# A change to a kernel

A Trainium2 kernel in Tile. Each change is traced through the code before it is run; then its result is given, and at the end why.

## The inputs

From the reference program:

~~~python
D_MODEL = 1024
BATCH = 1
SEQ = 256
DEPTH = 2
PLE_DIM = 256
HEAD_DIM = 128
MIX_WIDTH = D_MODEL
N_HEADS_A = MIX_WIDTH // (2 * HEAD_DIM)
A_QK_DIM = HEAD_DIM // 2
A_V_DIM = HEAD_DIM
N_HEADS_B = MIX_WIDTH // (2 * HEAD_DIM)
N_HEADS_C = MIX_WIDTH // HEAD_DIM
ROPE_THETA = 500000.0
ROPE_FRACTION = 4
QBLK = 128
DILATED_PATTERNS = ((128, 1), (512, 4), (2048, 16))
FORGET_BIAS_INIT = 2.0
RMS_EPS = 1e-6
N_EVEN = (DEPTH + 1) // 2
N_ODD = DEPTH // 2
A_QK_WIDTH = N_HEADS_A * 2 * A_QK_DIM
A_V_WIDTH = N_HEADS_A * A_V_DIM
B_WIDTH = N_HEADS_B * HEAD_DIM
EVEN_IN = 2 * A_QK_WIDTH + A_V_WIDTH + 3 * B_WIDTH + N_HEADS_B + MIX_WIDTH
ODD_IN = 4 * MIX_WIDTH
GRID_W = 64
CTX_LEN = 256
HEAD_DIM_2 = 64
A_HEADS = (D_MODEL // HEAD_DIM_2) // 2
A_KV_HEADS = 2
A_WIDTH = A_HEADS * HEAD_DIM_2
B_HEADS = (D_MODEL // HEAD_DIM_2) // 2
B_WIDTH_2 = B_HEADS * HEAD_DIM_2
DECAY_LORA = 64
ICLR_LORA = 64
GATE_LORA = 128
C_HEADS = D_MODEL // HEAD_DIM_2
C_KV_HEADS = 4
def setup_inputs(seed=0):
    out = dict(first_inputs(seed))
    for name, value in second_inputs(seed + 1).items():
        if name != "x":
            out[name + "_2"] = value
    return out
def setup_inputs(seed=0):
    import zlib
    import numpy as np
    out = dict(_drawn_inputs(seed))
    spreads = {}
    factors = {'norm_g': 4.308,
     'b_forget': 64.0,
     'qn_a': 8.0,
     'kn_a': 8.0,
     'qn_b': 8.0,
     'kn_b': 8.0,
     'lam_q1': 8.0,
     'lam_q2': 2.767,
     'subln_g': 8.0,
     'qn_c': 8.0,
     'kn_c': 8.0,
     'b_mod_2': 11.476,
     'q_gain_2': 64.0,
     'k_gain_2': 64.0,
     'rwkv_w2_2': 5.659,
     'rwkv_a0_2': 3.381,
     'rwkv_a2_2': 2.744,
     'rwkv_k_k_2': 64.0,
     'rwkv_k_a_2': 59.576,
     'rwkv_gn_w_2': 64.0,
     'rwkv_gn_b_2': 64.0,
     'sink_2': 177.449,
     'ctx_2': 5.187,
     'c_ctx_2': 5.608,
     'ffn_in_2': 4.73,
     'ffn_out_2': 4.756,
     'rwkv_r_k_2': 8.0,
     'odd_w_in_2': 8.0,
     'odd_w_out_2': 8.0}
    for name, (base, spread) in spreads.items():
        noise = np.random.default_rng([zlib.crc32(name.encode()), seed]).standard_normal(out[name].shape)
        drawn = base * np.exp(spread * noise) if base else spread * noise
        out[name] = __import__('jax').numpy.asarray(drawn.astype(out[name].dtype))
    for name, factor in factors.items():
        out[name] = (out[name] * factor).astype(out[name].dtype)
    return out
~~~

## The kernel

This version passes the check below. Parts that the changes do not touch are left out, as marked.

~~~python
import functools
import itertools
import math
from contextlib import ExitStack
import numpy as np
import concourse.bass as bass
import concourse.tile as tile
from concourse import mybir
from concourse._compat import with_exitstack
F32 = mybir.dt.float32
F32R = mybir.dt.float32r
AF = mybir.ActivationFunctionType
ALU = mybir.AluOpType
AX = mybir.AxisListType
PSUM = bass.MemoryType.PSUM
NEG = -1.0e30
# ... lines 17 to 23 stand in the diff
RW = 2
PRE = 1
WARM = 0
EN = 3
KT = 0
KB = 3
KS = 2
ORDER = (0, 0, 1) * 40
# ... lines 32 to 41 left out
def kernel_body(ctx: ExitStack, tc: tile.TileContext, A: dict, out: bass.AP, taps=None):
    nc = tc.nc
    V, S, E = nc.vector, nc.scalar, nc.tensor
    taps = taps or {}
    cpool = ctx.enter_context(tc.tile_pool(name="cpool", bufs=1))
    sm = ctx.enter_context(tc.tile_pool(name="sm", bufs=3))
    uid = [0]
    def nm(s):
        uid[0] += 1
        return f"{s}_{uid[0]}"
    psum, pstack = {}, []
    def open_psum(**conf):
        cm = tc.tile_pool(name=nm("pp"), bufs=1, space=PSUM)
        pool = cm.__enter__()
        pstack.append(cm)
        for tag, n in conf.items():
            psum[tag] = (pool, n)
    def close_psum():
        pstack.pop().__exit__(None, None, None)
    def pst(tag):
        pool, n = psum[tag]
        return pool.tile([128, 512], F32, tag=tag, name=nm(tag), bufs=n)
# ... lines 64 to 66 left out
    def const(name, pool=cpool, tag=None, queue=nc.sync):
        src = A[name]
        t = pool.tile(list(src.shape), F32, tag=tag or name, name=nm(name))
        queue.dma_start(out=t, in_=src)
        return t
# ... lines 72 to 78 left out
        V.tensor_tensor(out=lo, in0=src, in1=r32(hi), op=ALU.subtract)
    def wraw(src):
        raw = wpool[1].tile([128, 1024], F32, tag="wraw", name=nm("raw"), bufs=4)
        nc.sync.dma_start(out=raw[:, :src.shape[-1]], in_=src)
        return raw
    def wload(src, whole=False, raw=None):
        n = src.shape[-1]
        wp = wpool[1]
        raw = wraw(src) if raw is None else raw
        hi = wp.tile([128, 1024], F32R, tag="whi", name=nm("whi"), bufs=3)
# ... lines 89 to 92 left out
        E.matmul(out=ps, lhsT=ah, rhs=bh, start=first, stop=False)
        E.matmul(out=ps, lhsT=ah, rhs=bl, start=False, stop=False)
        E.matmul(out=ps, lhsT=al, rhs=bh, start=False, stop=last)
    def tt(o, a, b, op):
        V.tensor_tensor(out=o, in0=a, in1=b, op=op)
    def ts(o, a, s1, s2=None, op0=ALU.mult, op1=ALU.add):
        if s2 is None:
            V.tensor_scalar(out=o, in0=a, scalar1=s1, scalar2=None, op0=op0)
        else:
            V.tensor_scalar(out=o, in0=a, scalar1=s1, scalar2=s2, op0=op0, op1=op1)
    def stt(o, a, s, b, op0, op1):
        V.scalar_tensor_tensor(out=o, in0=a, scalar=s, in1=b, op0=op0, op1=op1)
# ... lines 105 to 109 left out
        V.reciprocal(out=r, in_=s)
# ... lines 111 to 117 left out
    def bc(ap, n):
        return ap.unsqueeze(2).to_broadcast([ap.shape[0], ap.shape[1], n])
# ... lines 120 to 133 left out
    def open_half(i, width=512):
# ... lines 135 to 138 left out
        for lst, tag in ((xh, "xh"), (xl, "xl")):
            t = pool.tile([128, 4, width], F32R, tag=tag, name=nm(tag))
            xb[i].append(t)
# ... lines 142 to 144 left out
    def close_half(i):
        halves.pop(i).__exit__(None, None, None)
    wpool = [None] * 5
    def open_w():
        wpool[0] = tc.tile_pool(name=nm("wp"), bufs=1, side="right")
        wpool[1] = wpool[0].__enter__()
    def close_w():
        wpool[0].__exit__(None, None, None)
    def open_wm(bufs=4):
        wpool[4] = bufs
        wpool[2] = tc.tile_pool(name=nm("wm"), bufs=1, side="right")
        wpool[3] = wpool[2].__enter__()
    def close_wm():
        wpool[2].__exit__(None, None, None)
# ... lines 159 to 162 left out
    raws = []
    for k in range(0, 8, 2):
        nc.sync.dma_start(out=xres[:, k:k + 2, 0:256], in_=A["xT"][:, k:k + 2])
        if len(raws) < RW:
            raws.append(wraw(A["w_in_even"][4, k // 2]))
# ... lines 168 to 173 stand in the diff
            E.transpose(ps[:, j * 128:(j + 1) * 128], s, ident)
        copy(dst, ps[:, :len(srcs) * 128])
    def acopy(d, s):
        S.copy(out=d, in_=s)
    def vcopy(d, s):
        V.tensor_copy(out=d, in_=s)
    def sumsq(wk, cols):
        n = cols.stop - cols.start
        acc = wk.tile([128, n], F32, tag="acc", name=nm("acc"), bufs=2)
        for k in range(8):
            if k == 0:
                S.activation(out=acc[:, :n], in_=xres[:, 0, cols], func=AF.Square)
            else:
                sq = wk.tile([128, n], F32, tag="sq", name=nm("sq"), bufs=2)
                S.activation(out=sq[:, :n], in_=xres[:, k, cols], func=AF.Square)
                tt(acc[:, :n], acc[:, :n], sq[:, :n], ALU.add)
        ps = pst("sc")
        for t in range(n // 128):
            E.matmul(out=ps[:, t:t + 1], lhsT=acc[:, t * 128:(t + 1) * 128], rhs=ones[:, 0:1], start=True, stop=True)
# ... lines 193 to 236 stand in the diff
    rate = list(FT)
    def fill(n=1):
        for _ in range(n):
            next(stream[0], None)
    def weave(*gens):
        live = [[iter(g), n] for g, n in gens]
# ... lines 243 to 248 left out
    def merge(order, *gens):
        for i in order:
            next(gens[i], None)
            yield
        for g in gens:
            yield from g
    def drain():
        for _ in stream[0]:
            pass
    def rope_tables(pool, half):
        dim = half * 2
        inv = const(f"inv{half}", pool)
        posi = pool.tile([128, 2], mybir.dt.int32, tag="posi", name=nm("posi"))
        nc.sync.dma_start(out=posi, in_=A["positions"])
        pos = pool.tile([128, 2], F32, tag="pos", name=nm("pos"))
        vcopy(pos, posi)
        res = []
        for t in range(2):
            ang = pool.tile([128, half], F32, tag=f"ang{half}", name=nm("ang"), bufs=2)
            ts(ang, inv, pos[:, t:t + 1])
            both = []
            for shift, add in ((0.25, math.pi / 2), (0.0, 0.0)):
                n = pool.tile([128, half], F32, tag=f"rn{half}", name=nm("rn"), bufs=2)
                r = pool.tile([128, half], F32, tag=f"rr{half}", name=nm("rr"), bufs=2)
                ts(n, ang, 1.0 / (2 * math.pi), shift)
                ts(n, n, 12582912.0, op0=ALU.add)
                ts(n, n, 12582912.0, op0=ALU.subtract)
# ... lines 276 to 284 left out
                o = pool.tile([128, half], F32, tag=f"sc{half}{add > 0}", name=nm("sc"), bufs=2)
# ... lines 286 to 289 left out
    def gain_tables(pool, gain, cs, half):
        d = gain.shape[-1]
        res = []
        for t in range(2):
            cos, sin = cs[t]
            C = pool.tile([128, d], F32, tag=nm("C"), name=nm("C"))
# ... lines 296 to 329 left out
    def qk_heads(wk, ps, rstd, G, rope, gain, post, dst):
# ... lines 331 to 336 left out
        ss, rs = small(G, "ss"), small(G, "rs")
        V.tensor_reduce(out=ss, in_=sq.rearrange("p (g d) -> p g d", g=G), axis=AX.X, op=ALU.add)
# ... lines 339 to 343 left out
        if rope is not None:
            C, Z = rope
# ... lines 346 to 390 left out
        V.tensor_tensor_reduce(out=s[:, :n], in0=ps, in1=bias, scale=-1.0, scalar=3.0e38, op0=ALU.add, op1=ALU.min, accum_out=m)
        S.activation(out=p[:, :n], in_=s[:, :n], func=AF.Exp, bias=m, scale=-1.0, accum_out=z)
        return p, z
    def pv(wk, p, n, vt, c, o):
        nk = n // 128
        pt = wk.tile([128, 256], F32, tag="pt", name=nm("pt"), bufs=3)
        ps = pst("tr")
# ... lines 398 to 404 left out
    def even_layer(l):
        with tc.tile_pool(name=nm("ev"), bufs=1) as pk, tc.tile_pool(name=nm("evw"), bufs=2) as wk:
# ... lines 407 to 535 left out
    def odd_layer(l):
        with tc.tile_pool(name=nm("od"), bufs=1) as pk, tc.tile_pool(name=nm("odw"), bufs=2) as wk:
# ... lines 538 to 576 left out
    def ple(l, en=None):
        with tc.tile_pool(name=nm("pl"), bufs=1) as pk, tc.tile_pool(name=nm("plw"), bufs=2) as wk:
# ... lines 579 to 608 left out
    class Entry:
        def __init__(self, l, i, T, tags=("sc", "sc", "sc", "sc"), ahead=True):
# ... lines 611 to 613 left out
            self.acc = self.tile("acc", 512)
# ... lines 615 to 621 left out
        def tile(self, tag, n, bufs=1):
            return (self.left or self.wk).tile([128, n], F32, tag=tag, name=nm(tag), bufs=bufs)
        def raw(self, k, vs):
# ... lines 625 to 650 left out
        def spread(self, copy=True, t0=0, n=None):
# ... lines 652 to 657 left out
            if copy:
                self.rb = self.tile("rbs", 512)
                acopy(self.rb[:, :self.T], ps[:, :self.T])
        def norm(self, k):
            m, i, T = mods[self.l], self.i, self.T
            x, y = self.tile("nx", 512, 2), self.tile("ny", 512, 2)
            tt(x[:, :T], xres[:, k, :T], (self.ps if k < EN else self.rb)[:, :T], ALU.mult)
            for v in range(T // 256):
                c = slice(v * 256, v * 256 + 256)
                S.activation(out=y[:, c], in_=x[:, c], func=AF.Identity, scale=m[:, i + 1, k, v:v + 1], bias=m[:, i, k, v:v + 1])
            split(xh[k][:, :T], xl[k][:, :T], y[:, :T])
        def norm_half(self, k, v):
            m, i, c = mods[self.l], self.i, slice(v * 256, v * 256 + 256)
            y, b = self.tile("ny", 256, 3), m[:, i, k, v:v + 1]
            stt(y, xres[:, k, c], m[:, i + 1, k, v:v + 1], self.ps[:, 0:256], ALU.mult, ALU.mult)
            S.activation(out=xh[k][:, c], in_=y, func=AF.Identity, bias=b)
            stt(xl[k][:, c], y, b, r32(xh[k][:, c]), ALU.add, ALU.subtract)
        def products(self, ws):
            T = self.T
            pss = [pst("mm")[:, :T] for _ in ws]
            for k in range(8):
                f = slice(k * 128, (k + 1) * 128)
                for ps, (hi, lo, raw) in zip(pss, ws):
# ... lines 681 to 683 left out
                if k == KB:
                    ps = pst(self.tags[1])
                    for n, w in enumerate(ws):
                        for g in range(8):
                            a = g % 4 * 32
                            E.matmul(out=ps[a:a + 32, n * 128:(n + 1) * 128], lhsT=self.bz[:, g], rhs=w[2][:, g * 128:(g + 1) * 128],
                                     start=g < 4, stop=g > 3)
                    row = self.tile("row", 384)
                    acopy(row[:, :128 * len(ws)], ps[:, :128 * len(ws)])
                if k == KS:
                    self.spread()
            ps = pst(self.tags[3])
            for n in range(len(ws)):
                E.matmul(out=ps[:, 2 * n:2 * n + 2], lhsT=row[:, n * 128:(n + 1) * 128], rhs=msel[:, 0:2], start=True, stop=True)
            self.add = small(6, "bs")
            vcopy(self.add[:, :2 * len(ws)], ps[:, :2 * len(ws)])
# ... lines 700 to 707 stand in the diff
    ple(0)
    tap("h2", xres[:, :, 0:256])
    odd_layer(1)
    tap("h3", xres[:, :, 0:256])
    drain()
    for k in range(8):
        nc.sync.dma_start(out=xres[:, k, 256:512], in_=A["ctxT"][:, k])
# ... lines 715 to 718 left out
    def resid(l, i, T):
        m = mods[l]
        def ev(k, ps):
            for v in range(T // 256):
                c = slice(v * 256, v * 256 + 256)
                stt(xres[:, k, c], ps[:, c], m[:, i, k, v:v + 1], xres[:, k, c], ALU.mult, ALU.add)
        return ev
    def also(ev, en, n=8):
        def both(k, ps):
# ... lines 728 to 730 left out
            elif not en.ahead:
                en.square(k, slice(0, en.T))
            elif k < n:
                en.raw(k, tuple(range(en.T // 256)))
            if en.store is not None:
                nc.sync.dma_start(out=en.store[:, k], in_=xres[:, k])
# ... lines 737 to 742 stand in the diff
                if part == 0:
                    cm = tc.tile_pool(name=nm("ffe"), bufs=1)
                    en.left = cm.__enter__()
                    ws = [wload(A["ffn_in"][l, s, u // 2, u % 2], True) for u in range(2 if T == 512 else 3)]
# ... lines 747 to 753 left out
                    for v in range(T // 256):
                        c = slice(v * 256, v * 256 + 256)
                        S.activation(out=g[:, c], in_=g[:, c], func=AF.Silu, bias=en.add[:, v:v + 1])
                        stt(g[:, c], up[:, c], en.add[:, 2 + v:3 + v], g[:, c], ALU.add, ALU.mult)
# ... lines 758 to 764 left out
                for j in range(1 - min(part, 1), nf):
                    pss = []
                    first = gate1 if part == 0 and j == 1 else None
                    for u in range(2):
                        if u == 0 and first is not None:
                            continue
                        hi, lo = wload(A["ffn_in"][l, s, f0 + j, u])
                        fill(fills[2])
                        ps = pst("mm")
                        for k in range(8):
                            w = slice(k * 128, (k + 1) * 128)
                            mm3(ps[:, :T], hi[:, w], lo[:, w], xh[k][:, :T], xl[k][:, :T], k == 0, k == 7)
                        pss.append(ps)
# ... lines 778 to 785 left out
                if part == 2 and nxt:
                    drain()
# ... lines 788 to 794 left out
    def head_norm(wk, x, G, post):
        sq = wk.tile([128, 512], F32, tag="qsq", name=nm("qsq"), bufs=1)
        S.activation(out=sq[:, :G * 64], in_=x, func=AF.Square)
        ss, rs = small(G, "ss"), small(G, "rs")
        V.tensor_reduce(out=ss, in_=sq[:, :G * 64].rearrange("p (g d) -> p g d", g=G), axis=AX.X, op=ALU.add)
# ... lines 800 to 812 left out
    def gqa(get, units, store, sink=None, mask=None, tags=("sc", "tr", "po")):
        for q, kv, nk, qS, K, vt in units:
            N = nk * 128
            if True:
                den, nmx, rz = (small(4, c) for c in ("den", "nmx", "rz"))
                pt = get("gpt")[:, :4 * N].rearrange("p (j a q) -> p j a q", j=nk, a=4)
# ... lines 819 to 873 left out
    def halves_of(wk, y, G, dup, dst):
# ... lines 875 to 885 left out
        for i in range(0, n, 4):
            transpose4(dst[:, i:i + 4], [r32(yy[:, i + j].rearrange("p a d -> p (a d)")) for j in range(4)],
                       lambda o, s: (acopy if i else vcopy)(o, s.rearrange("p (j t) -> p j t", j=4)))
    def even_mixer(l, en):
        T = 512
        close_psum()
        with tc.tile_pool(name=nm("em"), bufs=1) as pk, tc.tile_pool(name=nm("rf"), bufs=2) as fp, \
                tc.tile_pool(name=nm("emd"), bufs=1, space=bass.MemoryType.DRAM) as dp:
            open_psum(fr=1, wm=1)
            open_psum(mm=3, sc=1, tr=1, gg=1)
            def dram(name, *shape):
                return dp.tile([128, *shape], F32, tag=name, name=name)
            D = dict(q=dram("qd", 4, 8, 128), k=dram("kd", 4, 512), vv=dram("vvd", 4, 128), o=dram("oTd", 8, 512), g=dram("gd", 4, 512), x=en.store, f=dram("fd", 12, 512), lo=dram("lod", 3, 512), v=dram("vd", 4, 512))
            rc = const("rcols", pk)
            C = {n: const(n, pk) for n in ("rwkv_w2", "rwkv_a2", "rtri", "gmask", "tmask", "eye2", "sgn")}
            a0 = const("rwkv_a0", pk)
            C["ha0"] = pk.tile([128, 2, 4], F32, tag="ha0", name="ha0")
            ts(C["ha0"], a0, 0.5)
            C["kah"] = pk.tile([128, 2, 4], F32, tag="kah", name="kah")
            ts(C["kah"][:, 0], rc[:, 1], 0.5)
            ts(C["kah"][:, 1], rc[:, 1], -0.5, 1.0)
            bon = pk.tile([128, 4, 8], F32, tag="bon", name="bon")
            order = []
            for i, (t0, t1) in enumerate(((2, 3), (0, 1))):
                order += [dict(d=d, t=t, u=u, i=i) for u, (d, t) in enumerate(((0, t0), (1, t1), (0, t1), (1, t0)))]
            dq = [dp.tile([64, 1040], F32, tag=f"dq{n}", name=nm("dq")) for n in range(NS)]
            dy = [dp.tile([64, 1040], F32, tag=f"dy{n}", name=nm("dy")) for n in range(NS)]
# ... lines 913 to 919 stand in the diff
            ts(c0, c0, -1.0, 1.0)
            def shift(j, x, f):
                S.activation(out=f, in_=x, func=AF.Copy, scale=c0[:, j:j + 1])
                f2, x2 = f.rearrange("p (s t) -> p s t", s=2), x.rearrange("p (s t) -> p s t", s=2)
                stt(f2[:, :, 1:256], x2[:, :, 0:255], mu[:, 0, j:j + 1], f2[:, :, 1:256], ALU.mult, ALU.add)
                stt(f2[:, :, 0:255], x2[:, :, 1:256], mu[:, 1, j:j + 1], f2[:, :, 0:255], ALU.mult, ALU.add)
                return f
            def low(j, f):
                if j != 1:
                    S.activation(out=f, in_=f, func=AF.Tanh if j == 0 else AF.Sigmoid)
                nc.sync.dma_start(out=D["lo"][:, j], in_=f)
            with tc.tile_pool(name=nm("emn"), bufs=1) as wk:
                en.left = wk
                pss = en.products([wload(A["even_r"][12 + j], True) for j in range(2)])
                for k in range(EN):
                    en.norm(k)
                for j in range(2):
                    z, f = en.tile("fu", 512), en.tile("fg", 512, 2)
                    tt(z, pss[j], en.rb, ALU.mult)
                    for v in range(2):
                        c = slice(v * 256, v * 256 + 256)
                        ts(z[:, c], z[:, c], en.add[:, 2 * j + v:2 * j + v + 1], op0=ALU.add)
# ... lines 942 to 944 left out
                pre = {14: wload(A["even_r"][14]), 4: wload(A["even_r"][4])} if GA[0][0] == "l" else {}
                prek = [wload(A["even_kv"][g]) for g in range(2)] if GA[0][0] == "k" else ()
                preq = [wload(A["even_q"][0])] if GA[1][0] == "q" else ()
            en.close()
            close_wm()
            close_x()
            held = [tc.tile_pool(name=nm("ru"), bufs=2), tc.tile_pool(name=nm("rs"), bufs=1)]
            C["up"], C["us"] = [held[0].__enter__(), None], held[1].__enter__()
            with tc.tile_pool(name=nm("ga"), bufs=1) as ga, tc.tile_pool(name=nm("emw"), bufs=2) as wk:
                zt = ga.tile([128, 260], F32, tag="zt", name="zt")
                V.memset(zt, 0.0)
# ... lines 956 to 976 left out
                def do_k(_):
                    pss = proj_tok(A["even_kv"], 4, 256, 4, pre=prek)
                    for t in range(4):
# ... lines 980 to 983 left out
                        rs = head_norm(wk, x, 2, None)
# ... lines 985 to 993 left out
                def do_q(_):
                    pss = proj_tok(A["even_q"], 4, pre=preq)
                    for t in range(4):
# ... lines 997 to 999 left out
                        rs = head_norm(wk, x, 8, 0.125)
# ... lines 1001 to 1009 left out
                def shifted(j):
                    hi, lo = pre.pop(j, None) or wload(A["even_r"][j])
                    ps = pst("mm")
                    for k in range(8):
                        w = slice(k * 128, (k + 1) * 128)
# ... lines 1015 to 1018 left out
                def do_r(f):
# ... lines 1020 to 1024 left out
                    stt(rk, rf, rc[:, 2, f:f + 1], kf, ALU.mult, ALU.mult)
                    ps = pst("fr")
                    for i, x in enumerate((sq, rk)):
                        for t in range(4):
                            c = 8 * i + 2 * t
                            E.matmul(out=ps[:, c:c + 2], lhsT=x[:, t * 128:(t + 1) * 128], rhs=hsel, start=True, stop=True)
                    vcopy(bon[:, :, 2 * f:2 * f + 2], ps[:, 8:16].rearrange("p (t a) -> p t a", t=4))
                    rs = small(8, "kkrs")
                    rsq(rs, ps[:, 0:8], 1.0, 1e-6, tag="kk")
                    ps = pst("fr")
                    for t in range(4):
                        rb = wk.tile([128, 2, 64], F32, tag="rb", name=nm("rb"))
                        vcopy(rb, bc(rs[:, 2 * t:2 * t + 2], 64))
                        E.matmul(out=ps[:, t * 128:(t + 1) * 128], lhsT=rb.rearrange("p a b -> p (a b)"), rhs=ident, start=True, stop=True)
                    kk = wk.tile([128, 512], F32, tag="kk", name=nm("kk"), bufs=1)
                    stt(kk, kf, rc[:, 0, f:f + 1], ps, ALU.mult, ALU.mult)
                    for i, x in enumerate((rf, kf, kk)):
                        nc.sync.dma_start(out=D["f"][:, 4 * i + f], in_=x)
                units = [rwkv_in(fp, C, D, un) for un in order]
# ... lines 1044 to 1047 left out
                def solve(u):
                    rwkv_solve(C, order[u])
                def do_v(f):
                    vf = shifted(8 + f)
                    stage(D["v"][:, :, f * 128:(f + 1) * 128], 4, [vf[:, t * 128:(t + 1) * 128] for t in range(4)])
# ... lines 1053 to 1059 stand in the diff
            close_half(0)
            open_psum(gg=1, m=2, y=1, sc=1, tr=1)
            rwkv(C, D, order, (front, back, solve), bon, yac)
            for cm in reversed(held):
                cm.__exit__(None, None, None)
            return mixed(l, D, yac)
    def rwkv(C, D, order, stages, bon, yac):
        front, back, solve = stages
        with tc.tile_pool(name=nm("rk"), bufs=1) as pk:
            eye2 = C["eye2"]
            C["lw"] = []
            for n in range(2):
                C["lw"].append([pk.tile([128, 4, 4, 64], F32, tag=f"lw{n}{ch}", name=nm("lw")) for ch in range(2)])
# ... lines 1073 to 1075 left out
            for n in range(2):
                x = pk.tile([128, 2, 2, 4, 64], F32, tag=f"si{n}", name=nm("si"))
                nc.gpsimd.memset(x, 0.0)
                for par in range(2):
                    hb = half(1 - par)
# ... lines 1081 to 1090 stand in the diff
                def steps(p):
                    tiles = ((2, 3), (0, 1))[p // 2]
                    z = {(un["d"], un["t"]): un["z"] for un in order[4 * (p // 2):2 * p + 2]}
                    for n in (0, 1) if p % 2 == 0 else (2, 3):
                        yield from rwkv_step(n, tiles, z, si, yac)
                ahead = 2
                for n in range(8 + ahead):
# ... lines 1098 to 1103 left out
                    if n >= ahead:
                        u = n - ahead
                        for _ in rwkv_maps(C, D, order[u]):
                            fill(rate[3])
                            next(side, None)
                        if u % 2:
                            for _ in steps(u // 2):
                                fill(rate[4])
                            if u == 3:
                                side = itertools.chain(*(g for t in (2, 3) for g in (gates(D, bon, tm, t), readout(D, tm, t, yac[:, t % 2], True))),
# ... lines 1114 to 1121 stand in the diff
        open_psum(**MAIN)
        open_half(0)
        open_half(1)
        open_w()
        open_x()
        open_wm()
        with tc.tile_pool(name=nm("ro"), bufs=2) as wk:
            def operand(j, c):
                o = wk.tile([128, 512], F32, tag="orel", name=nm("orel"))
                nc.sync.dma_start(out=o[:, c], in_=D["o"][:, j, c])
                split(xh[j][:, c], xl[j][:, c], o[:, c])
            side = []
            for t in (0, 1):
                tm = {n: wk.tile([128, 512], F32, tag="ro" + n, name=nm("ro")) for n in ("G", "H", "y2")}
                for i, n in enumerate("GH"):
                    nc.sync.dma_start(out=tm[n], in_=D["g"][:, 2 * t + i])
                side.append(readout(D, tm, t, yac[:, t], False))
            for j in range(4):
                operand(j, slice(0, 512))
            side = itertools.chain(*side)
            def ahead(m):
                nc.sync.dma_start(out=xres[:, m], in_=D["x"][:, m])
                next(side, None)
                if m >= 4:
                    operand(m, slice(256, 512))
            out_proj(A["even_out"], 4, xh, xl, resid(l, 5, 512), ahead)
            for _ in side:
                pass
            for t in (0, 1):
                def cp(_, s, t=t):
                    for j in range(4):
                        k, tk = 4 + j, slice(t * 128, (t + 1) * 128)
# ... lines 1154 to 1156 left out
            out_proj(A["even_out"], 4, xh[4:], xl[4:], also(resid(l, 5, 512), en, 4), k0=4)
            for k in range(4, 8):
                en.raw(k, (0, 1))
# ... lines 1160 to 1165 left out
    def gates(D, bon, tm, t):
        G, H = tm["G"], tm["H"]
# ... lines 1168 to 1174 left out
        ps = pst("fr")
        E.matmul(out=ps, lhsT=tm["gl"][:, tok], rhs=tm["g2"], start=True, stop=True)
# ... lines 1177 to 1182 left out
    def readout(D, tm, t, y, turn):
        y2 = tm["y2"]
        yg, y2g = (a.rearrange("p (h d) -> p h d", h=8) for a in (y, y2))
        s1, s2, mean, rs = (small(8, c) for c in ("gm", "gv", "gu", "gr"))
        V.tensor_reduce(out=s1, in_=yg, axis=AX.X, op=ALU.add)
# ... lines 1188 to 1191 left out
        V.tensor_reduce(out=s2, in_=y2g, axis=AX.X, op=ALU.add)
# ... lines 1193 to 1202 left out
    def even_attention(D, pool, tags):
        def get(tag):
            n, b = (512, 2) if tag == "gp" else (2048, 1)
            return pool.tile([128, n], F32, tag=tag, name=nm(tag), bufs=b)
        def store(q, kv, s):
            o = pool.tile([128, 2, 128], F32, tag="go", name=nm("go"), bufs=2)
            acopy(o, s)
            nc.sync.dma_start(out=D["o"][:, 2 * kv:2 * kv + 2, q * 128:(q + 1) * 128], in_=o)
        def units():
            vv = pool.tile([128, 4, 128], F32, tag="vv", name="vv1")
            nc.sync.dma_start(out=vv, in_=D["vv"])
            u = []
            for kv in range(2):
                for q, nk in enumerate((4, 4, 2, 2)):
                    if q == 0:
                        yield from u
                        u = []
                        K = pool.tile([128, 2, 512], F32R, tag="K", name=nm("K"))
                        nc.sync.dma_start(out=r32(K), in_=D["k"][:, 2 * kv:2 * kv + 2])
                    qS = pool.tile([128, 4, 128], F32R, tag="qS", name=nm("qS"), bufs=2)
                    nc.sync.dma_start(out=r32(qS), in_=D["q"][:, q, 4 * kv:4 * kv + 4])
                    u.append((q, kv, nk, qS, K[:, :, 512 - nk * 128:], vv[:, 4 - nk:, kv * 64:(kv + 1) * 64]))
                    if len(u) > 1:
                        yield u.pop(0)
            yield from u
        return gqa(get, units(), store, tags=tags)
# ... lines 1229 to 1238 left out
            return pool.tile(list(shape), F32, tag=tag, name=nm(tag), **({"bufs": bufs} if bufs else {}))
        wa = w512("wa", (128, 2, 128))
        nc.sync.dma_start(out=wa[db], in_=D["lo"][db, 0:2, tok])
        ps = pst("fr")
        E.matmul(out=ps, lhsT=wa[db, 0], rhs=C["rwkv_w2"][db, :], start=True, stop=True)
# ... lines 1244 to 1252 left out
        ps = pst("fr")
# ... lines 1254 to 1260 left out
        ps = pst("fr")
# ... lines 1262 to 1264 left out
        at, kd = ak[:, :, 0:4:3], ak[:, :, 1:3]
# ... lines 1266 to 1314 left out
        yield dict(ar=ar, g=g)
# ... lines 1316 to 1373 left out
        ps = pst("m")
# ... lines 1375 to 1377 left out
        ps = pst("m")
# ... lines 1379 to 1415 left out
        ps = pst("y")
# ... lines 1417 to 1423 left out
        ps = pst("y")
# ... lines 1425 to 1436 left out
    def odd_mixer(l, en):
        with tc.tile_pool(name=nm("om"), bufs=1) as pk, tc.tile_pool(name=nm("omw"), bufs=2) as wk:
# ... lines 1439 to 1466 left out
            pss = proj_tok(A["odd_kv"], 3, tok0=1)
            for t in range(3):
                x = wk.tile([128, 256], F32, tag="ks", name=nm("ks"))
                y = wk.tile([128, 256], F32, tag="ky", name=nm("ky"))
                acopy(vt[:, t], pss[t][:, 256:512])
                acopy(x, pss[t][:, 0:256])
# ... lines 1473 to 1482 left out
            def attend(c):
                units = [(q, kv, 3, qS[:, 4 * kv:4 * kv + 4, q * 128:(q + 1) * 128], K[:, kv], vt[:, :, kv * 64:(kv + 1) * 64])
                         for kv in (2 * c, 2 * c + 1) for q in range(2)]
                return gqa(get, units, store, (sk0, sink, pads), wmask, ("mm", "sc", "po"))
            oc = [[t[:, :, 256:512] for t in xb[c]] for c in range(2)]
            def proj(c):
                ev = resid(l, 5, 256)
                return out_steps(A["odd_out"], 4, [oc[c][0][:, k] for k in range(4)], [oc[c][1][:, k] for k in range(4)], also(ev, en) if c else ev, k0=4 * c)
            ob = oc[0]
            weave((queries(1), 1), (attend(0), 18), (stream[0], 8))
            ob = oc[1]
            weave((attend(1), 4), (proj(0), 1))
            for _ in stream[0]:
                pass
            en = Entry(l, 6, 256)
# ... lines 1498 to 1504 stand in the diff
    en = ffn(0, 0, 512, en, (0, 3, 512, ("sc", "gg", "tr", "sc")), xd)
# ... lines 1506 to 1521 stand in the diff
    en = ffn(1, 1, 256, en, (None, 0, 256))
    tap("f6", xres)
    with tc.tile_pool(name="fin", bufs=1) as wk:
        en.left = wk
# ... lines 1526 to 1533 left out
    close_wm()
# ... lines 1535 to 1538 left out
def _cols(v):
    n = v.shape[-1] // 128
    return np.moveaxis(v.reshape(v.shape[:-1] + (n, 128)), -1, 0)
def _rows(*vs):
    r = np.concatenate([np.asarray(v).reshape(-1) for v in vs])
    return np.broadcast_to(r, (128, r.size))
def _kmaj(w):
    return w.reshape(w.shape[0] // 128, 128, w.shape[1]).transpose(1, 0, 2)
def _feat_chunks(w):
    k = w.shape[0] // 128
    m = w.shape[1] // 128
    return w.reshape(k, 128, m, 128).transpose(2, 1, 0, 3).reshape(m, 128, k * 128)
def _tok_chunks(w, width=512, kper=2):
    n = w.shape[1] // width
    return w.reshape(8 // kper, kper, 128, n, width).transpose(3, 0, 2, 1, 4).reshape(n, 8 // kper, 128, kper * width)
def _constants():
    i = np.arange(128)
    t = np.arange(256)
    f = np.float32
    c = {"ident": np.eye(128, dtype=f)}
    q = np.arange(256).reshape(2, 128)
    causal = q[:, :, None] >= t[None, None, :]
    c["cmask"] = np.where(causal, 0.0, NEG).astype(f).transpose(1, 0, 2)
    d = q[:, :, None] - t[None, None, :]
    cnt = ((d >= 0) & (d <= 128)).astype(int) + ((d >= 0) & (d % 4 == 0)) + ((d >= 0) & (d % 16 == 0))
    c["dmask"] = np.where(cnt > 0, np.log(np.maximum(cnt, 1)), NEG).astype(f).transpose(1, 0, 2)
    win = np.where((np.abs(d) <= 128) & (t >= 128), 0.0, NEG)[:, :, 128:]
    c["wmask"] = np.concatenate([win, np.zeros((2, 128, 256))], -1).astype(f).transpose(1, 0, 2)
    c["pads"] = (i[:, None] + 1).astype(f)
    c["tri"] = (q[:, :, None] <= t[None, None, :]).astype(f).transpose(1, 0, 2)
    same = (i[:, None] // 64) == (i[None, :] // 64)
    a, b = i[:, None], i[None, :]
    sc = -0.5 * math.exp(-0.5)
    c["rtri"] = np.stack([same & (a <= b), same & (a >= b)], 1).astype(f) * f(sc)
    r, s = np.arange(64)[:, None], np.arange(64)[None, :]
    gm = np.stack([np.stack([s > r, s >= r], 1), np.stack([s < r, s <= r], 1)], 1).astype(f)
    gm = np.concatenate([gm, gm], 0)[:, :, ::-1].reshape(128, 2, 1, 128)
    own = np.where((i[:, None] // 64) == np.arange(2)[None, :], -1.0, 1.0).astype(f)
    c["sgn"] = own
    c["gmask"] = gm * own[:, None, :, None]
    low = [((r // n > s // n) & (r // (2 * n) == s // (2 * n))).astype(f) for n in (16, 32)]
    tm = np.stack([np.stack([m, m.T], 1) for m in low], 1)
# ... lines 1581 to 1586 stand in the diff
    ang = np.concatenate([(t // 64).astype(f)[:, None] * inv, (t % 64).astype(f)[:, None] * inv], -1).astype(np.float64)
    cos, sin = np.repeat(np.cos(ang), 2, -1), np.repeat(np.sin(ang), 2, -1)
    sin[:, 0::2] *= -1
    c["ropec"] = np.stack([cos, sin], 1).astype(f).reshape(2, 128, 2, 64).transpose(1, 0, 2, 3)
    for h, v in INV_FREQ.items():
        c[f"inv{h}"] = np.broadcast_to(np.array(v, f), (128, h))
    return c
def _layout(x):
    o = dict(_constants())
    o["xT"] = x["x"][0].T.reshape(8, 128, 256).transpose(1, 0, 2)
    o["ctxT"] = x["ctx_2"][0].T.reshape(8, 128, 256).transpose(1, 0, 2)
    o["pT"] = x["p"][:, 0].transpose(0, 2, 1).reshape(2, 2, 128, 256).transpose(0, 2, 1, 3)
    o["positions"] = x["positions"][0].reshape(2, 128).T
    o["norm_g"] = _cols(x["norm_g"])
    w = x["w_in_even"][0]
    o["w_in_even"] = np.concatenate([_tok_chunks(w[:, a:a + 512]) for a in (0, 512, 1536, 2048, 1024, 2560, 3076, 3588)], 0)
    o["w_f"] = _kmaj(w[:, 3072:3076]).reshape(128, 32)
    o["b_forget"] = _rows(x["b_forget"])
    o["rows_a"] = _rows(x["qn_a"], x["kn_a"], x["qn_b"], x["kn_b"], x["subln_g"])
    lam = np.stack([x["lam_q1"][0], x["lam_k1"][0], x["lam_q2"][0], x["lam_k2"][0]]).reshape(1, 2, 2, 64)
    o["lam"] = np.broadcast_to(lam, (128, 2, 2, 64))
    o["w_out_even"] = _feat_chunks(x["w_out_even"][0])
    o["w_in_odd"] = _tok_chunks(x["w_in_odd"][0])
    o["rows_c"] = _rows(x["qn_c"], x["kn_c"])
    o["w_out_odd"] = _feat_chunks(x["w_out_odd"][0])
    o["w_ple"] = np.stack([_feat_chunks(v).reshape(2, 4, 128, 256).transpose(0, 2, 1, 3).reshape(2, 128, 1024) for v in x["w_ple"]])
# ... lines 1613 to 1619 stand in the diff
    fo = x["ffn_out_2"]
    parts = [[[_feat_chunks(w[f0 * 128:(f0 + n) * 128]) for f0, n in FF_PARTS] for w in v] for v in fo]
    o["ffn_out8"] = np.stack([np.stack([w[0] for w in v]) for v in parts])
    o["ffn_out7"] = np.stack([np.stack([np.stack(w[1:]) for w in v]) for v in parts])
    w = x["even_w_in_2"][0]
    o["even_q"] = _tok_chunks(w[:, 0:512])[0]
    o["even_kv"] = _tok_chunks(w[:, 512:768], 256, 4)[0]
# ... lines 1627 to 1631 left out
    o["rwkv_w2"] = x["rwkv_w2_2"][0].reshape(128, 512)
    o["rwkv_a0"] = _cols(x["rwkv_a0_2"][0])
    o["rwkv_a2"] = x["rwkv_a2_2"][0].reshape(128, 512)
    o["rwkv_g2"] = x["rwkv_g2_2"][0]
    o["rcols"] = _cols(np.stack([x["rwkv_k_k_2"][0], x["rwkv_k_a_2"][0], x["rwkv_r_k_2"][0].reshape(512)]))
    o["gn"] = np.broadcast_to(np.stack([x["rwkv_gn_w_2"][0], x["rwkv_gn_b_2"][0]]), (128, 2, 512))
    w = x["odd_w_in_2"][0]
    o["odd_q"] = _tok_chunks(w[:, 0:1024])
    o["odd_kv"] = _tok_chunks(w[:, 1024:1536])[0]
# ... lines 1641 to 1644 left out
def _build(arrays, taps=()):
    import concourse.bacc as bacc
    nc = bacc.Bacc("TRN2", target_bir_lowering=False, num_devices=1)
    A = {n: nc.dram_tensor(f"in_{n}", a.shape, mybir.dt.from_np(a.dtype), kind="ExternalInput").ap() for n, a in arrays.items()}
    out = nc.dram_tensor("out_0", (128, 8, 256), F32, kind="ExternalOutput").ap()
    tp = {n: (nc.dram_tensor(f"tap_{n}", s, F32, kind="ExternalOutput").ap() if s else None) for n, s in dict(taps).items()}
    with tile.TileContext(nc) as tc:
        kernel_body(tc, A, out, tp)
# ... lines 1653 to 1660 left out
~~~

## The check

Each version is built for the chip and then run in the instruction-level simulator with its race detector on. The run must end, and the outputs must be finite and agree with the reference within bounds. A version can fail by a data race, a semaphore race, a deadlock, NaN or inf, wrong values, a read of memory that it has not written, or a refusal by the build. The simulator fills memory that was never written with NaN and refuses most reads of bytes that still belong to an earlier tile. Tile gives a tile its slot at its first write; tiles of one tag take their slots in the order in which the code first writes them, while other ready work may be reordered; a deadlock over slots is found when the kernel is built.

## Change 1, to the kernel above

~~~diff
--- before.py
+++ after.py
@@ -17,7 +17,7 @@
 NS = 4
 GA = "l0 q0 r0 r1 r2 r3 k0 f0 v0 b0 s0 f1 f2 b1 f3 s1 v1 v2 v3"
 GA = [(c[0], int(c[1])) for c in GA.split()]
-NM = 72
+MA = 2
 FT = (2, 1, 2, 0, 2)
 FE = {8: (2, 2, 2, 1, 2), 9: (2, 2, 2, 0, 2)}
 FR = 1
@@ -168,6 +168,11 @@
     open_wm()
     open_psum(**MAIN)
     msel = const("msel", queue=nc.scalar)
+    dsel = const("dsel", queue=nc.scalar)
+    mod_c = cpool.tile([128, 8, 2], F32, tag="modc", name="modc")
+    mod_1 = cpool.tile([128, 34], F32, tag="onecol", name="onecol")
+    V.memset(mod_1, 0.0)
+    V.memset(mod_1[:, 2:3], 1.0)
     def transpose4(dst, srcs, copy, tag="tr"):
         ps = pst(tag)
         for j, s in enumerate(srcs):
@@ -193,44 +198,101 @@
         r = small(n // 128, "rstd")
         rsq(r, ps[:, :n // 128], 1.0 / 1024, 1e-6, tag="nm")
         return r
-    mods = {}
+    mods, mpool = {}, [None]
     md = ctx.enter_context(tc.tile_pool(name="md", bufs=1))
-    def modulation(l):
+    def vectors(l):
         m = cpool.tile([128, 9, 8, 2], F32, tag=f"mod{l}", name=nm("mod"))
         mods[l] = m
+        bm = md.tile([128, 72], F32, tag="bm", name=nm("bm"))
+        nc.sync.dma_start(out=bm, in_=A["b_mod"][l])
+        return m, bm
+    def modulation_first():
+        m, bm = vectors(0)
         cc = md.tile([128, 8, 2], F32, tag="cc", name=nm("cc"))
         nc.sync.dma_start(out=cc, in_=A["cvec"])
         cz = md.tile([128, 8, 42], F32, tag="cz", name=nm("cz"))
         V.memset(cz, 0.0)
         S.activation(out=cz[:, :, 10:12], in_=cc, func=AF.Silu)
-        bm = md.tile([128, 72], F32, tag="bm", name=nm("bm"))
-        nc.sync.dma_start(out=bm, in_=A["b_mod"][l])
-        for r in range(3):
-            ps = pst("wm")
-            for hf in range(2):
-                for c in range(6):
-                    for g in range(2):
-                        raw = wpool[3].tile([128, 4, 256], F32, tag="mraw", name=nm("raw"), bufs=wpool[4])
-                        nc.sync.dma_start(out=raw.rearrange("p a b -> p (a b)"), in_=A["w_mod"][l, 12 * r + 6 * hf + c, g])
-                        for j in range(4):
-                            E.matmul(out=ps[32 * j:32 * j + 32, hf * 256:hf * 256 + 256], lhsT=cz[:, 4 * g + j, 10 - 2 * c:42 - 2 * c], rhs=raw[:, j],
-                                     start=c == 0 and g == 0, stop=c == 5 and g == 1)
-                        if hf * c * g < 5:
-                            yield
-            row = wpool[3].tile([128, 512], F32, tag="row", name=nm("row"), bufs=1)
-            acopy(row, ps)
-            pt = pst("wm")
-            for j in range(4):
-                E.matmul(out=pt[:, 12 * j:12 * j + 12], lhsT=row[:, j * 128:(j + 1) * 128], rhs=msel, start=True, stop=True)
-            for hf in range(2):
-                mv = m[:, 3 * r:3 * r + 3].rearrange("p i k v -> p (i k) v")[:, 12 * hf:12 * hf + 12].rearrange("p (c u) v -> p u c v", u=2)
-                bv = bm[:, 24 * r + 12 * hf:24 * r + 12 * hf + 12].rearrange("p (c u) -> p u c", u=2)
-                pv_ = pt[:, 24 * hf:24 * hf + 24].rearrange("p (u c v) -> p u c v", u=2, v=2)
-                for u in range(2):
-                    tt(mv[:, u], pv_[:, u], bc(bv[:, u], 2), ALU.add)
-            ts(m[:, 3 * r + 1], m[:, 3 * r + 1], 1.0, op0=ALU.add)
-            if r != 1:
-                ts(m[:, 3 * r + 2], m[:, 3 * r + 2], 0.5)
+        vcopy(mod_c, cz[:, :, 10:12])
+        mods["bm"] = bm
+        ps = pst("wm")
+        for hf in range(2):
+            for c in range(6):
+                for g in range(2):
+                    raw = wpool[3].tile([128, 4, 256], F32, tag="mraw", name=nm("raw"), bufs=wpool[4])
+                    nc.sync.dma_start(out=raw.rearrange("p a b -> p (a b)"), in_=A["w_mod0"][6 * hf + c, g])
+                    for j in range(4):
+                        E.matmul(out=ps[32 * j:32 * j + 32, hf * 256:hf * 256 + 256], lhsT=cz[:, 4 * g + j, 10 - 2 * c:42 - 2 * c], rhs=raw[:, j],
+                                 start=c == 0 and g == 0, stop=c == 5 and g == 1)
+                    if hf * c * g < 5:
+                        yield
+        row = wpool[3].tile([128, 512], F32, tag="row", name=nm("row"), bufs=1)
+        acopy(row, ps)
+        pt = pst("wm")
+        for j in range(4):
+            E.matmul(out=pt[:, 12 * j:12 * j + 12], lhsT=row[:, j * 128:(j + 1) * 128], rhs=msel, start=True, stop=True)
+        for hf in range(2):
+            mv = m[:, 0:3].rearrange("p i k v -> p (i k) v")[:, 12 * hf:12 * hf + 12].rearrange("p (c u) v -> p u c v", u=2)
+            bv = bm[:, 12 * hf:12 * hf + 12].rearrange("p (c u) -> p u c", u=2)
+            pv_ = pt[:, 24 * hf:24 * hf + 24].rearrange("p (u c v) -> p u c v", u=2, v=2)
+            for u in range(2):
+                tt(mv[:, u], pv_[:, u], bc(bv[:, u], 2), ALU.add)
+        ts(m[:, 1], m[:, 1], 1.0, op0=ALU.add)
+        ts(m[:, 2], m[:, 2], 0.5)
+        yield
+    def modulation(l, rs):
+        if l in mods:
+            m, bm = mods[l], mods["bm"]
+        else:
+            m, bm = vectors(l)
+            V.memset(m[:, 6:9], 0.0)
+        work = [(r, q, k) for r in rs for q in range(3) for k in range(8)]
+        raws = []
+        def load(n):
+            if n < len(work):
+                r, q, k = work[n]
+                raw = wpool[3].tile([128, 1024], F32, tag="mraw", name=nm("raw"), bufs=wpool[4])
+                nc.sync.dma_start(out=raw, in_=A["w_mod"][l, 3 * r + q, k])
+                raws.append(raw)
+        for n in range(MA):
+            load(n)
+        for n, (r, q, k) in enumerate(work):
+            load(n + MA)
+            nv = 1 if l == 1 and r == 2 else 2
+            if k == 0:
+                acc = mpool[0].tile([128, 2, 1024], F32, tag="macc", name=nm("macc"))
+                if q == 0:
+                    ps = pst("wm")
+            raw = raws.pop(0)
+            for v in range(nv):
+                c = mod_c[:, k, v:v + 1]
+                if k == 0:
+                    ts(acc[:, v], raw, c)
+                else:
+                    stt(acc[:, v], raw, c, acc[:, v], ALU.mult, ALU.add)
+            if k == 7:
+                for v in range(nv):
+                    for hf in range(2):
+                        j = 2 * v + hf
+                        E.matmul(out=ps[32 * j:32 * j + 32], lhsT=mod_1[:, 2 - q:34 - q], rhs=acc[:, v, hf * 512:hf * 512 + 512],
+                                 start=q == 0, stop=q == 2)
+                if q == 2:
+                    yield
+                    row = wpool[3].tile([128, 512], F32, tag="row", name=nm("row"), bufs=1)
+                    p = slice(0, 64 * nv)
+                    acopy(row[p], ps[p])
+                    pt = pst("wm")
+                    for j in range(4):
+                        E.matmul(out=pt[:, 12 * j:12 * j + 12], lhsT=row[p, j * 128:(j + 1) * 128], rhs=dsel[p], start=True, stop=True)
+                    pq = pt[:, 0:48].rearrange("p (k j q) -> p j q k", k=4, j=4)
+                    bv = bm[:, 24 * r:24 * r + 24].rearrange("p (q k) -> p q k", q=3)
+                    for v in range(nv):
+                        for hf in range(2):
+                            h = slice(4 * hf, 4 * hf + 4)
+                            tt(m[:, 3 * r:3 * r + 3, h, v], pq[:, 2 * v + hf], bv[:, :, h], ALU.add)
+                    ts(m[:, 3 * r + 1, :, 0:nv], m[:, 3 * r + 1, :, 0:nv], 1.0, op0=ALU.add)
+                    if r != 1:
+                        ts(m[:, 3 * r + 2, :, 0:nv], m[:, 3 * r + 2, :, 0:nv], 0.5)
             yield
     stream = [iter(())]
     fills = [0, 0, 0]
@@ -700,8 +762,7 @@
             return pss
         def close(self):
             self.cm.__exit__(None, None, None)
-    both = [modulation(n) for n in range(2)]
-    stream[0] = itertools.islice(both[0], 24)
+    stream[0] = modulation_first()
     fills[:] = [1, 0, 0]
     even_layer(0)
     tap("h1", xres[:, :, 0:256])
@@ -737,6 +798,7 @@
         return both
     def ffn(l, s, T, en, nxt, store=None):
         with tc.tile_pool(name=nm("ff"), bufs=1) as pk, tc.tile_pool(name=nm("ffw"), bufs=2) as wk:
+            mpool[0] = pk
             hh = pk.tile([128, 8, 512], F32R, tag="hh", name=nm("hh"))
             hl = pk.tile([128, 8, 512], F32R, tag="hl", name=nm("hl"))
             for part, (f0, nf) in enumerate(FF_PARTS):
@@ -913,7 +975,6 @@
             for n, un in enumerate(order):
                 un["dq"], un["dy"], un["u"], un["up"] = dq[n % NS], dy[n % NS], n % 2, n % 4 // 2
             yac = pk.tile([128, 2, 512], F32, tag="yac", name="yac")
-            rest, stream[0] = stream[0], iter(())
             mu = const("rwkv_mu", pk)
             c0 = pk.tile([128, 15], F32, tag="c0", name="c0mu")
             tt(c0, mu[:, 0], mu[:, 1], ALU.add)
@@ -1053,7 +1114,6 @@
                 do = dict(k=do_k, q=do_q, l=do_l, r=do_r, v=do_v, f=front, b=back, s=solve)
                 for what, n in GA:
                     do[what](n)
-            stream[0] = rest
             close_psum()
             close_w()
             close_half(1)
@@ -1081,10 +1141,8 @@
                     for d in range(2):
                         acopy(x[hb, d, par], eye2[hb].unsqueeze(1).to_broadcast([64, 4, 64]))
                 si.append(x)
-            open_wm(2)
             with tc.tile_pool(name=nm("ru"), bufs=2) as up, tc.tile_pool(name=nm("rw"), bufs=1) as wk, tc.tile_pool(name=nm("at"), bufs=1) as ap:
-                mod, att = stream[0], even_attention(D, ap, ("sc", "tr", "tr"))
-                stream[0] = merge(ORDER, mod, att)
+                stream[0] = merge(ORDER, iter(()), even_attention(D, ap, ("sc", "tr", "tr")))
                 C["up"][1], C["wk"] = up, wk
                 tm = gate_consts(D, pk)
                 side = iter(())
@@ -1114,8 +1172,7 @@
                                                        *(gates(D, bon, tm, t) for t in (0, 1)))
                 for _ in side:
                     fill(FR)
-                fill(NM + 60)
-            close_wm()
+                drain()
     def mixed(l, D, yac):
         close_psum()
         close_psum()
@@ -1498,7 +1555,7 @@
             for _ in proj(1):
                 pass
         return en
-    stream[0] = itertools.islice(both[0], 24)
+    stream[0] = modulation(0, (1, 2))
     fills[:] = [0, 1, 1]
     dpool = ctx.enter_context(tc.tile_pool(name="xd", bufs=1, space=bass.MemoryType.DRAM))
     xd = dpool.tile([128, 8, 512], F32, tag="xrd", name="xrd")
@@ -1506,16 +1563,17 @@
     drain()
     tap("m0", mods[0])
     tap("f1", xres)
-    stream[0] = itertools.chain(both[0], itertools.islice(both[1], 48))
     en = even_mixer(0, en)
     tap("f2", xres)
     if "stop2" in taps:
         return
+    late = modulation(1, (0, 1, 2))
+    stream[0] = itertools.islice(late, 41)
     en = ffn(0, 1, 512, en, (1, 0, 512))
     tap("f3", xres)
+    stream[0] = late
     en = ffn(1, 0, 512, en, (1, 3, 512, ("sc",) * 4, False))
     tap("f4", xres)
-    stream[0] = both[1]
     fills[:] = [0, 0, 0]
     en = odd_mixer(1, en)
     tap("f5", xres)
@@ -1581,6 +1639,7 @@
     c["tmask"] = np.concatenate([tm, tm], 0)
     c["eye2"] = np.concatenate([np.eye(64, dtype=f)] * 2, 0)
     c["msel"] = (i[:, None] % 32 == np.arange(12)).astype(f)
+    c["dsel"] = (i[:, None] == np.arange(12) // 3 * 32 + np.arange(12) % 3).astype(f)
     c["hsel"] = np.stack([i < 64, i >= 64], 1).astype(f)
     nf = 16
     inv = (10000.0 ** (-np.arange(nf) / nf)).astype(f)
@@ -1613,7 +1672,8 @@
     o["w_ple_gate"] = np.stack([_feat_chunks(v) for v in x["w_ple_gate"]])
     cv = np.stack([x["c_2"][0], x["c_ctx_2"]])
     o["cvec"] = _cols(cv).transpose(0, 2, 1)
-    o["w_mod"] = np.stack([_tok_chunks(v, 256, 4) for v in x["w_mod_2"]])
+    o["w_mod0"] = _tok_chunks(x["w_mod_2"][0][:, :3072], 256, 4)
+    o["w_mod"] = np.stack([v.reshape(8, 128, 9, 1024).transpose(2, 0, 1, 3) for v in x["w_mod_2"]])
     o["b_mod"] = np.stack([v.reshape(72, 128).T for v in x["b_mod_2"]])
     fi = x["ffn_in_2"]
     o["ffn_in"] = np.stack([np.stack([_feat_chunks(w).reshape(2, 22, 128, 1024).transpose(1, 0, 2, 3) for w in v]) for v in fi])
~~~

### Trace

1. Hunks in order.
- Constants: `NM` goes, `MA = 2` arrives.
- Setup: `dsel` [128,12], `mod_c` [128,8,2] and `mod_1` [128,34] are added in `cpool`.
- Modulation: split into `vectors`, `modulation_first` (layer 0, r = 0, old method) and `modulation(l, rs)`. The last uses tags `mraw`, `macc`, `row` and PSUM tag `wm`.
- Stream at the start: now `modulation_first()`.
- `ffn`: sets `mpool[0] = pk`.
- `even_mixer`: the stash and restore of the stream are gone.
- `rwkv`: `open_wm(2)`/`close_wm()` are gone, the merge gets `iter(())`, and the final fill becomes `drain()`.
- Main sequence: `modulation(0, (1, 2))`, then `islice(late, 41)`, then `late`.
- Host: `dsel`, `w_mod0`, and a new `w_mod` layout.

2. `modulation_first`. `w_mod0` is `_tok_chunks(w[:, :3072], 256, 4)`, which gives (12, 2, 128, 1024). Indices `[6 * hf + c, g]` run to [11, 1], the old r = 0 chunks. The generator yields 23 times in the loop (hf=1, c=5, g=1 makes the product 5 and skips) and once at the end, matching the old `islice(..., 24)`. The evacuation has the old arithmetic with r = 0, including the +1 and the 0.5. `vcopy(mod_c, cz[:, :, 10:12])` follows the Silu write. The `drain()` after `odd_layer(1)` finishes it before `modulation(0, ...)` is created, so `mods[0]`, `mods["bm"]` and `mod_c` exist by then.

3. New weight layout. `v.reshape(8, 128, 9, 1024).transpose(2, 0, 1, 3)` gives (9, 8, 128, 1024), so `A["w_mod"][l, 3 * r + q, k]` is [128,1024]: input rows 128k.., output columns 1024(3r+q)... The tile `raw` is [128,1024], the same 4 KiB as the old `mraw`. `mod_c[:, k, v:v+1]` is the fp32 per-partition scalar for input feature 128k+p, and `cvec` is (128,8,2). The product and the running sum over k are right. k = 0 writes `acc[:, v]` by `ts`; k = 1 to 7 read it.

4. Partition sum. Is the one-hot window aimed well? `mod_1` is 0 except column 2. The slice `2 - q:34 - q` is 2:34, 1:33, 0:32 for q = 0, 1, 2, so the one sits at output row q. Output `ps[32j:32j+32]` with j = 2v+hf has 512 fp32 columns, one full bank. q = 0 starts each quadrant, q = 1 adds, q = 2 closes. The Trainium skill's PSUM page says that the start flag clears written-bits per bank and per written quadrant, so the four j groups do not clear each other, and rows other than q receive +0. The layout stands: `ps[32j+q, n]` holds output 1024(3r+q) + 512hf + n.

5. Transposition back. `dsel` has a one at row `c//3*32 + c%3`, so column 3j+q picks row 32j+q; the greatest row is 98. `pt[:, 12jj + 3j + q]` is feature 128jj+p. The rearrange `"p (k j q) -> p j q k"` with k=4, j=4 leaves q=3; `pq[:, 2v+hf]` is [128,3,4]. The destination `m[:, 3r:3r+3, h, v]` is [128,3,4], and `bv[:, :, h]` is also [128,3,4], from column 24r+8q+k. `b_mod` is (72,128).T, index 8(3r+q)+k. All agree. VectorE takes one PSUM input, `pq`; the bias is in SBUF.

6. Case nv = 1 (l = 1, r = 2). Only j = 0, 1 are written: partitions 0 to 63. Does anything read 64 to 127? `p = slice(0, 64 * nv)` limits `acopy(row[p], ps[p])`, and `row[p, ...]` with `dsel[p]` contracts over 64. All 48 columns of `pt` are written, columns 3j+q for j > 1 as zeros, and only v = 0 is read. `acc[:, 1]` stays unwritten and unread. For v = 1 in `m[:, 6:9]` the memset in the `else` arm gives zeros. The consumers are `Entry(l, 6, 256)` and `ffn(1, 1, 256, ...)`, whose printed loops over v run `T // 256` = 1 time. Unseen Entry lines may read both columns, but those bytes are finite and written.

7. Yields and the figure 41. Each (r,q,k) item ends with one `yield`; q=2, k=7 has one more. Per r that is 25. `islice(late, 41)` covers r = 0 (25) plus 16, the items q=0 and q=1 of r = 1. The stop is after q=1, k=7, whose matmuls precede the yield. Could a `macc` tile live past its `pk`? The next item is q=2, k=0, which takes a new `acc` from the new `mpool[0]`, so none straddles. What does straddle is `ps` in `MAIN` and two prefetched `mraw` tiles in the right-side pool; both pools stay open from `mixed` until the final `close_wm()`. In `ffn(0, 1, ...)`, `if part == 2 and nxt: drain()` consumes the islice to its end while `pk` is open. `ffn(1, 0, ...)` drains the other 34.

8. Are the vectors ready when used? Entry (0,3) needs r = 1 of layer 0; all 50 yields are drained in `ffn(0, 0, ...)`. The mixer's residual uses i = 5, not halved because `r != 1` is kept; `ffn(0, 1)` needs r = 2. Entry (1,0) needs layer 1 r = 0, complete at yield 25. Entry (1,3) and the odd mixer need r = 1 and 2, drained in `ffn(1, 0)`. Both Entry and this ordering rely on creation after the drain; the lines after it are left out.

9. Slots. With `MA = 2`, item n has n, n+1, n+2 in flight: three of four `mraw` slots. The reuse of slot n waits on the `ts`/`stt` of item n-4, coded earlier. `macc` has one slot: acc of q+1 waits for the matmuls of q, also earlier. `wm` has one bank: first writes go ps, pt, ps; pt waits for `acopy(row, ps)`, the next ps for the `tt` reads. Every wait points backward. `bm` has one slot: `vectors(1)` rewrites it after layer 0's last bias reads, which are coded earlier. The handle `mods["bm"]` is not used for l = 1, since `l in mods` is false there.

10. `even_mixer` and `rwkv`. The stream on entry is an exhausted generator, and `next(stream[0], None)` returns None, so dropping `rest` is harmless. `close_psum()` removes `MAIN`, but `late` has not begun, so no `wm` tile is open. `merge(ORDER, iter(()), att)` still yields for each 0 and steps attention at every third fill; `drain()` then completes it before pool `at` closes and before `mixed` reads `D["o"]`. The removed `open_wm(2)` and `close_wm()` are a pair; `mixed` calls `open_wm()` with 4 buffers. PSUM there is at most 1+1+1+2+1+1+1 = 8 banks; the `open_psum` calls are unchanged.

11. Space. `macc` adds 2·1024·4 = 8192 bytes in each ffn that runs modulation. The known residents are 16 KiB `xres`, 32 KiB for `xb`, 32 KiB for `hh`/`hl`, 16 KiB `wraw`, 12 KiB `whi`, 18 KiB of `wm`. Constants, Entry tiles and the low halves of the weights are not fully printed, so the total cannot be formed. `cpool` grows by under 1 KiB.

12. Leftover names. `NM` was read at the printed `fill(NM + 60)`, now gone; `both` at the printed islices, now gone. Further uses would be in unseen lines.

13. Weighing. No fault followed from any step. The riskiest access is the `macc` accumulator from a pool that closes while `late` is suspended; the yield count 25 + 16 = 41, with `if k == 0: acc = mpool[0].tile(...)`, closes it. The remaining exposure is the 8 KiB of SBUF and unseen lines. The forecast is a pass.

Verdict before the run: it passes the check (chance of passing: 85 in 100).

### Result

The version passed the check. It also gave the right result on a Trainium2 chip.

## Why change 1 passed

A near version deadlocked:

~~~text
DeadlockException: Deadlock detected!
Tile mod_2635_12812 (needed by I-13738, InstTensorTensor from kernel.py::97) is waiting for a slot of tag 'mod1' of pool 'cpool' (bufs=1); all of that tag's slots are held by mod1_103.
Tile macc_2824_14083 (needed by I-14084, InstTensorScalarPtr from kernel.py::100) is waiting for a slot of tag 'macc' of pool 'ff_2585' (bufs=1); all of that tag's slots are held by macc_2778_13777.
Tile raw_2835_14157 (needed by I-14158, InstDMACopy from kernel.py::254) is waiting for a slot of tag 'mraw' of pool 'wm_2477' (bufs=4); all of that tag's slots are held by raw_2812_14002, raw_2818_14042, raw_2823_14081, raw_2830_14122.
[cut]
~~~

From that version to this one:

~~~diff
--- before.py
+++ after.py
@@ -171,5 +171,5 @@
     dsel = const("dsel", queue=nc.scalar)
     mod_c = cpool.tile([128, 8, 2], F32, tag="modc", name="modc")
-    mod_1 = cpool.tile([128, 34], F32, tag="mod1", name="mod1")
+    mod_1 = cpool.tile([128, 34], F32, tag="onecol", name="onecol")
     V.memset(mod_1, 0.0)
     V.memset(mod_1[:, 2:3], 1.0)
@@ -246,4 +246,5 @@
         else:
             m, bm = vectors(l)
+            V.memset(m[:, 6:9], 0.0)
         work = [(r, q, k) for r in rs for q in range(3) for k in range(8)]
         raws = []
~~~

The easiest place to break was the tag of the new one-hot tile. `vectors(l)` allocates `m` in `cpool` under `tag=f"mod{l}"`, which is `mod1` for layer 1, and `cpool` has `bufs=1`. This version writes `mod_1 = cpool.tile([128, 34], F32, tag="onecol", name="onecol")`, so the two tiles have separate slots.

The near version used `tag="mod1"`. Its message says that `mod_2635_12812`, needed by an `InstTensorTensor`, waits for tag `mod1`, held by `mod1_103`. In that version the first write of the layer-1 vectors is the `tt(m[:, 3 * r:3 * r + 3, h, v], ...)` of r = 0. `mod_1` cannot be released there: the matmuls with `lhsT=mod_1[:, 2 - q:34 - q]` for r = 1 and r = 2 come later in the code and cannot go ahead of this `tt`, since their `ps` needs the one `wm` bank, which `pt` of r = 0 holds until the `tt` reads. The rule, that tiles of one tag share its slots, is stated by the message. The waits on `macc` and `mraw` are likely consequences.

The other changed line, `V.memset(m[:, 6:9], 0.0)`, moves the first write earlier and fills column v = 1, which r = 2 of layer 1 never computes. By itself it would not free the shared slot (not run). The resumed stream is sound too: 25 + 16 = 41 yields end after a `macc` tile's last matmuls.

The trace in hindsight. The forecast was right. Step 7 closed the suspended stream soundly: 41 yields, then 34 of 75, with no `macc` tile crossing pools. Step 6 rightly tied the memset to finite v = 1 bytes. But no step compared `tag="onecol"` with `tag=f"mod{l}"`. Step 9 went over the slots of `mraw`, `macc`, `wm` and `bm` and left out `cpool`'s tags, so the risk that the near version met was not closed, and step 13 ranked `macc` as riskiest instead. Steps 8, 11 and 12 leaned on left-out lines. The result settles for this version the doubts on SBUF space and on leftover names.

To carry over. When a change adds a long-lived tile to a pool with `bufs=1`, compare its tag with every tag of that pool, expanding formatted ones such as `f"mod{l}"` for each value, and check whether the holder is still read after the other tile's first write.
